# Moving the latent transposes ahead of the last v projection, with new PSUM banks and SBUF homes for the split latent operands

A Trainium2 kernel in raw Bass, reviewed for correctness before it was run.

## The reference

~~~python
import jax, jax.numpy as jnp
from jax import lax
import numpy as np
D_MODEL = 1024
BATCH = 1
SEQ = 512
DEPTH = 1
CHUNK = 64
MIX_WIDTH = D_MODEL
GM_WIDTH = MIX_WIDTH // 2
GM_BLOCK = 128
GM_GROUPS = 4
GM_CH = GM_WIDTH // GM_GROUPS
MLA_HEADS = 8
QK_NOPE = 64
QK_ROPE = 32
QK_DIM = QK_NOPE + QK_ROPE
V_DIM = 64
MLA_WIDTH = MLA_HEADS * V_DIM
Q_LORA = 384
KV_LORA = 256
ROPE_THETA = 10000.0
Q_BLOCK = 128
IN_COLS = 2 * GM_WIDTH + Q_LORA + KV_LORA + QK_ROPE
N_EXPERTS = 64
TOP_K = 8
N_GROUPS = 8
TOPK_GROUPS = 4
EXPERT_FF = 256
SHARED_FF = 256
ROUTED_SCALE = 2.5
EXPERT_BLOCK = 8
EPS = 1e-6
kernel_name = "hybrid_gmlp_mla_moe_adaln_trunk"
def rms_norm(x, g):
    xf = x.astype(jnp.float32)
    y = xf * lax.rsqrt(jnp.mean(xf * xf, axis=-1, keepdims=True) + EPS)
    return (y * g.astype(jnp.float32)).astype(x.dtype)
def layer_norm(x, g, b):
    xf = x.astype(jnp.float32)
    mu = jnp.mean(xf, axis=-1, keepdims=True)
    xc = xf - mu
    y = xc * lax.rsqrt(jnp.mean(xc * xc, axis=-1, keepdims=True) + EPS)
    return (y * g.astype(jnp.float32) + b.astype(jnp.float32)).astype(x.dtype)
def rope_tables(positions):
    inv_freq = 1.0 / (ROPE_THETA ** (jnp.arange(0, QK_ROPE, 2, dtype=jnp.float32) / QK_ROPE))
    ang = positions.astype(jnp.float32)[..., None] * inv_freq
    return jnp.cos(ang)[:, :, None, :], jnp.sin(ang)[:, :, None, :]
def apply_rope(x, cos, sin):
    xf = x.astype(jnp.float32)
    x1, x2 = jnp.split(xf, 2, axis=-1)
    return jnp.concatenate([x1 * cos - x2 * sin, x1 * sin + x2 * cos], axis=-1).astype(x.dtype)
def gmlp_mixer(uv, ln_g, ln_b, w_s, b_s):
    B, S, _ = uv.shape
    uv = jax.nn.gelu(uv, approximate=False)
    u, v = jnp.split(uv, 2, axis=-1)
    v = v.reshape(B, S // GM_BLOCK, GM_BLOCK, GM_GROUPS, GM_CH)
    v = layer_norm(v, ln_g, ln_b)
    mask = jnp.tril(jnp.ones((GM_BLOCK, GM_BLOCK), dtype=w_s.dtype))
    ws = w_s * mask
    gate = jnp.einsum('gts,bnsgc->bntgc', ws, v) + b_s.T[:, :, None]
    return u * gate.reshape(B, S, GM_WIDTH)
def chunk_causal_attention(q, k, v):
    B, S, H, Dq = q.shape
    nb = S // Q_BLOCK
    scale = QK_DIM ** -0.5
    k_chunk = jnp.arange(S) // CHUNK
    qb = jnp.moveaxis(q.reshape(B, nb, Q_BLOCK, H, Dq), 1, 0)
    def block(args):
        q_blk, i = args
        q_chunk = (i * Q_BLOCK + jnp.arange(Q_BLOCK)) // CHUNK
        s = jnp.einsum('bqhd,bkhd->bhqk', q_blk, k).astype(jnp.float32) * scale
        allowed = k_chunk[None, :] <= q_chunk[:, None]
        s = jnp.where(allowed, s, -jnp.inf)
        p = jax.nn.softmax(s, axis=-1).astype(v.dtype)
        return jnp.einsum('bhqk,bkhd->bqhd', p, v)
    out = lax.map(block, (qb, jnp.arange(nb)))
    return jnp.moveaxis(out, 0, 1).reshape(B, S, H, v.shape[-1])
def mla_mixer(q_lat, kv_lat, k_pe, cos, sin, q_a_g, w_q_up, kv_a_g, w_kv_up, q_norm_g, k_norm_g):
    B, S, _ = q_lat.shape
    q = (rms_norm(q_lat, q_a_g) @ w_q_up).reshape(B, S, MLA_HEADS, QK_DIM)
    kv = (rms_norm(kv_lat, kv_a_g) @ w_kv_up).reshape(B, S, MLA_HEADS, QK_NOPE + V_DIM)
    k_nope, v = kv[..., :QK_NOPE], kv[..., QK_NOPE:]
    k_pe_h = jnp.broadcast_to(k_pe[:, :, None, :], (B, S, MLA_HEADS, QK_ROPE))
    k = jnp.concatenate([k_nope, k_pe_h], axis=-1)
    q = rms_norm(q, q_norm_g)
    k = rms_norm(k, k_norm_g)
    q = jnp.concatenate([q[..., :QK_NOPE], apply_rope(q[..., QK_NOPE:], cos, sin)], axis=-1)
    k = jnp.concatenate([k[..., :QK_NOPE], apply_rope(k[..., QK_NOPE:], cos, sin)], axis=-1)
    out = chunk_causal_attention(q, k, v)
    return out.reshape(B, S, MLA_WIDTH)
def moe_ffn(h, w_router, router_bias, w_gate, w_up, w_down, ws_gate, ws_up, ws_down):
    B, S, D = h.shape
    t = h.reshape(-1, D)
    n_tok = t.shape[0]
    scores = jax.nn.sigmoid((t @ w_router).astype(jnp.float32))
    biased = scores + router_bias.astype(jnp.float32)
    grp = biased.reshape(n_tok, N_GROUPS, N_EXPERTS // N_GROUPS)
    grp_score = jnp.sum(lax.top_k(grp, 2)[0], axis=-1)
    _, gidx = lax.top_k(grp_score, TOPK_GROUPS)
    gmask = jnp.sum(jax.nn.one_hot(gidx, N_GROUPS, dtype=jnp.float32), axis=-2)
    emask = jnp.repeat(gmask, N_EXPERTS // N_GROUPS, axis=-1) > 0
    _, eidx = lax.top_k(jnp.where(emask, biased, -jnp.inf), TOP_K)
    w = jnp.take_along_axis(scores, eidx, axis=-1)
    w = w / jnp.sum(w, axis=-1, keepdims=True) * ROUTED_SCALE
    combine = jnp.sum(jax.nn.one_hot(eidx, N_EXPERTS, dtype=jnp.float32) * w[..., None], axis=1)
    combine = combine.astype(t.dtype)
    routed = jnp.zeros_like(t)
    for e0 in range(0, N_EXPERTS, EXPERT_BLOCK):
        sl = slice(e0, e0 + EXPERT_BLOCK)
        hg = jnp.einsum('nd,edf->nef', t, w_gate[sl])
        hu = jnp.einsum('nd,edf->nef', t, w_up[sl])
        hw = jax.nn.silu(hg) * hu * combine[:, sl, None]
        routed = routed + jnp.einsum('nef,efd->nd', hw, w_down[sl])
    shared = (jax.nn.silu(t @ ws_gate) * (t @ ws_up)) @ ws_down
    return (routed + shared).reshape(B, S, D)
def setup_inputs(seed: int = 0) -> dict:
    key = jax.random.key(seed)
    ks = jax.random.split(key, 32)
    L, D = DEPTH, D_MODEL
    def nrm(k, shape, scale):
        return jax.random.normal(k, shape, dtype=jnp.float32) * scale
    def gain(k, shape):
        return 1.0 + 0.02 * jax.random.normal(k, shape, dtype=jnp.float32)
    offset = jax.random.randint(ks[2], (BATCH, 1), 0, 256, dtype=jnp.int32) * CHUNK
    positions = offset + jnp.arange(SEQ, dtype=jnp.int32)[None, :]
    return {
        "x": nrm(ks[0], (BATCH, SEQ, D), 1.0),
        "c": nrm(ks[1], (BATCH, D), 1.0),
        "positions": positions,
        "norm_mix_g": gain(ks[3], (L, D)),
        "norm_ffn_g": gain(ks[4], (L, D)),
        "w_ada": nrm(ks[5], (L, D, 6 * D), 0.5 * D ** -0.5),
        "b_ada": nrm(ks[6], (L, 6 * D), 0.02),
        "w_in": nrm(ks[7], (L, D, IN_COLS), D ** -0.5),
        "gm_ln_g": gain(ks[8], (L, GM_GROUPS, GM_CH)),
        "gm_ln_b": nrm(ks[9], (L, GM_GROUPS, GM_CH), 0.02),
        "gm_ws": nrm(ks[10], (L, GM_GROUPS, GM_BLOCK, GM_BLOCK), GM_BLOCK ** -0.5),
        "gm_bs": gain(ks[11], (L, GM_GROUPS, GM_BLOCK)),
        "q_a_g": gain(ks[12], (L, Q_LORA)),
        "w_q_up": nrm(ks[13], (L, Q_LORA, MLA_HEADS * QK_DIM), Q_LORA ** -0.5),
        "kv_a_g": gain(ks[14], (L, KV_LORA)),
        "w_kv_up": nrm(ks[15], (L, KV_LORA, MLA_HEADS * (QK_NOPE + V_DIM)), KV_LORA ** -0.5),
        "q_norm_g": gain(ks[16], (L, QK_DIM)),
        "k_norm_g": gain(ks[17], (L, QK_DIM)),
        "out_norm_g": gain(ks[18], (L, MIX_WIDTH)),
        "w_out": nrm(ks[19], (L, MIX_WIDTH, D), MIX_WIDTH ** -0.5),
        "w_router": nrm(ks[20], (L, D, N_EXPERTS), D ** -0.5),
        "router_bias": nrm(ks[21], (L, N_EXPERTS), 0.01),
        "w_exp_gate": nrm(ks[22], (L, N_EXPERTS, D, EXPERT_FF), D ** -0.5),
        "w_exp_up": nrm(ks[23], (L, N_EXPERTS, D, EXPERT_FF), D ** -0.5),
        "w_exp_down": nrm(ks[24], (L, N_EXPERTS, EXPERT_FF, D), EXPERT_FF ** -0.5),
        "w_sh_gate": nrm(ks[25], (L, D, SHARED_FF), D ** -0.5),
        "w_sh_up": nrm(ks[26], (L, D, SHARED_FF), D ** -0.5),
        "w_sh_down": nrm(ks[27], (L, SHARED_FF, D), SHARED_FF ** -0.5),
    }
def reference(x, c, positions, norm_mix_g, norm_ffn_g, w_ada, b_ada, w_in,
              gm_ln_g, gm_ln_b, gm_ws, gm_bs, q_a_g, w_q_up, kv_a_g, w_kv_up,
              q_norm_g, k_norm_g, out_norm_g, w_out, w_router, router_bias,
              w_exp_gate, w_exp_up, w_exp_down, w_sh_gate, w_sh_up, w_sh_down):
    cos, sin = rope_tables(positions)
    c_act = jax.nn.silu(c)
    o1 = 2 * GM_WIDTH
    o2 = o1 + Q_LORA
    o3 = o2 + KV_LORA
    for l in range(DEPTH):
        mod = c_act @ w_ada[l] + b_ada[l]
        sh1, sc1, g1, sh2, sc2, g2 = [m[:, None, :] for m in jnp.split(mod, 6, axis=-1)]
        h = rms_norm(x, norm_mix_g[l]) * (1.0 + sc1) + sh1
        proj = h @ w_in[l]
        gm_out = gmlp_mixer(proj[..., :o1], gm_ln_g[l], gm_ln_b[l], gm_ws[l], gm_bs[l])
        mla_out = mla_mixer(proj[..., o1:o2], proj[..., o2:o3], proj[..., o3:], cos, sin,
                            q_a_g[l], w_q_up[l], kv_a_g[l], w_kv_up[l], q_norm_g[l], k_norm_g[l])
        mixed = jnp.concatenate([rms_norm(gm_out, out_norm_g[l, :GM_WIDTH]),
                                 rms_norm(mla_out, out_norm_g[l, GM_WIDTH:])], axis=-1)
        x = x + g1 * (mixed @ w_out[l])
        h = rms_norm(x, norm_ffn_g[l]) * (1.0 + sc2) + sh2
        x = x + g2 * moe_ffn(h, w_router[l], router_bias[l], w_exp_gate[l], w_exp_up[l],
                             w_exp_down[l], w_sh_gate[l], w_sh_up[l], w_sh_down[l])
    return x
_drawn_inputs = setup_inputs
def setup_inputs(seed=0):
    import zlib
    import numpy as np
    out = dict(_drawn_inputs(seed))
    spreads = {}
    factors = {'norm_mix_g': 4.232,
     'gm_ln_g': 27.906,
     'gm_ln_b': 32.392,
     'gm_bs': 23.117,
     'q_a_g': 8.0,
     'kv_a_g': 4.703,
     'q_norm_g': 5.923,
     'k_norm_g': 8.0,
     'out_norm_g': 3.948,
     'norm_ffn_g': 2.926}
    for name, (base, spread) in spreads.items():
        noise = np.random.default_rng([zlib.crc32(name.encode()), seed]).standard_normal(out[name].shape)
        drawn = base * np.exp(spread * noise) if base else spread * noise
        out[name] = __import__('jax').numpy.asarray(drawn.astype(out[name].dtype))
    for name, factor in factors.items():
        out[name] = (out[name] * factor).astype(out[name].dtype)
    return out
~~~

## The kernel before

This version passed the check below.

Parts that the change does not touch are left out, as marked.

~~~python
from contextlib import ExitStack
import numpy as np
import concourse.bass as bass
from concourse import mybir
F32 = mybir.dt.float32
F32R = mybir.dt.float32r
I32 = mybir.dt.int32
ALU = mybir.AluOpType
ACT = mybir.ActivationFunctionType
AX = mybir.AxisListType
P = 128
KB = 1024
BIG = 8192.0
LAST = 1024.0
NEG = -1.0e30
EPS = 1e-6
CHUNK = 64
TOP_K = 8
N_GROUPS = 8
TOPK_GROUPS = 4
ROUTED_SCALE = 2.5
ROPE_THETA = 10000.0
TWO_PI = (6.28125, 0.00193500518798828125, float(2 * np.pi - 6.28125 - 0.00193500518798828125))
PI_BELOW = 3.1415925
MAGIC = 1.5 * 2.0 ** 23
def trunk_kernel(nc, a, out):
    S, D = a["x"].shape[1:]
    T = S // P
    C = D // P
    GW = a["gm_ln_g"].shape[1] * a["gm_ln_g"].shape[2]
    GG, GB = a["gm_ws"].shape[1:3]
    QL, KL = a["q_a_g"].shape[1], a["kv_a_g"].shape[1]
    QC, KC = QL // P, KL // P
    QD = a["q_norm_g"].shape[1]
    H = a["w_q_up"].shape[2] // QD
    KVD = a["w_kv_up"].shape[2] // H
    VD = (D - GW) // H
    NOPE = KVD - VD
    ROPE = QD - NOPE
    RH = ROPE // 2
    IN = a["w_in"].shape[2]
    LAT = IN - 2 * GW
    NE, _, FF = a["w_exp_gate"].shape[1:]
    FC = FF // P
    EG = NE // N_GROUPS
    BANK = 512
    ADA = a["w_ada"].shape[2] // BANK
    ADA_FIRST = 4
    HK = C // 2
    MAXX = 32
    NSMALL = 9
    scale = float(QD) ** -0.5
    inv_freq = (1.0 / (np.float32(ROPE_THETA) ** (np.arange(0, ROPE, 2, dtype=np.float32) / np.float32(ROPE)))).astype(np.float32)
    h2_dram = nc.dram_tensor("h2_rows", [S, D + NE], F32).ap()
    out_rows = out.rearrange("b s d -> (b s) d")
    with ExitStack() as ctx:
        SLAB = 207 * KB
        ctx.enter_context(nc.sbuf_tensor("slab", [P, SLAB // 4], F32))
        base = nc.sbuf_base - SLAB
        def at(name, kb, shape, dt=F32):
            return nc.alloc_sbuf_tensor_at(name, shape, dt, offset=base + int(kb * KB))
        def sem(name):
            return ctx.enter_context(nc.semaphore(name))
        bank = [ctx.enter_context(nc.psum_tensor(f"bank{i}", [P, BANK], F32)) for i in range(8)]
# ... lines 65 to 69 left out
        w_lat = at("w_lat_sb", 72, [P, C, LAT])
        ada_w = [at(f"ada_w{i}", kb, [P, C, BANK]) for i, kb in enumerate((94, 110, 40))]
        h = at("h_sb", 126, [P, T, D])
        hT = at("hT", 143, [P, C, S])
        first_w = [at(f"first_w{i}", kb, [P, HK, D]) for i, kb in enumerate((94, 110, 167, 40))]
        acc_sh1 = at("acc_sh1", 159, [P, D])
        acc_g1 = at("acc_g1", 28, [P, D])
        bias0 = [at(f"bias0_{i}", kb, [P, BANK]) for i, kb in enumerate((163, 165, 16))]
        u = at("u_sb", 16, [P, T, GW])
        v = at("v_sb", 167, [P, T, GW])
        vn = at("vn_sb", 175, [P, T, GW])
        lat = at("lat_sb", 175, [P, T, LAT])
        w_q = at("w_q_sb", 126, [P, QC, H * QD])
        w_kv = at("w_kv_sb", 135, [P, KC, H * KVD])
        q = at("q_sb", 96, [P, T, H, QD])
        k = at("k_sb", 108, [P, T, H, QD])
        sq = [at(f"sq_sb{i}", 6 * i, [P, 2, H, QD]) for i in range(2)]
        rt = [[at(f"rope_t{s}_{i}", kb + 0.5 * i, [P, H, RH]) for i in range(4)] for s, kb in enumerate((12, 124))]
        turn = [[at(f"turn{s}_{i}", 14 + s + 0.25 * i, [P, T, RH]) for i in range(4)] for s in range(2)]
        vv = at("vv_sb", 72, [P, T, H, VD])
        qT = at("qT", 80, [P, H, S])
        kT = at("kT", 159, [P, H, S])
        w_q_high = at("w_q_high", 80, [P, QC, H * QD], F32R)
        w_q_low = at("w_q_low", 126, [P, QC, H * QD], F32R)
        w_kv_high = [at(f"w_kv_high{i}", kb, [P, H * KVD], F32R) for i, kb in enumerate((159, 89))]
        w_kv_low = at("w_kv_low", 135, [P, KC, H * KVD], F32R)
        latT_high = at("latT_high", 56, [P, QC + KC, S], F32R)
        latT_low = [at(f"latT_low{i}", kb, [P, S], F32R) for i, kb in enumerate((66, 68, 70, 163, 165))]
        assert (QC, KC) == (3, 2)
        NPB = 3
        NSB, NTB = 3, 2
        FILL = 3
        prob = [at(f"prob{i}", 112 + 2 * i, [P, S]) for i in range(NPB)]
        probT = [at(f"probT{i}", 118 + 2 * i, [P, S]) for i in range(NPB)]
        mixed = at("mixed", 0, [P, T, D])
        osq = at("osq", 124, [P, GW])
        w_out = at("w_out_sb", 40, [P, C, D])
        w_out_high = [at(f"w_out_high{i}", kb, [P, C // 4, D], F32R) for i, kb in enumerate((96, 104, 126, 134))]
        w_out_low = at("w_out_low", 40, [P, C, D], F32R)
        mixT_high = [at(f"mixT_high{i}", kb, [P, C, 2 * P], F32R) for i, kb in enumerate((143, 159))]
        mixT_low = [at(f"mixT_low{i}", kb, [P, C, 2 * P], F32R) for i, kb in enumerate((151, 167))]
        h2 = at("h2_sb", 80, [P, T, D])
        h2T = at("h2T", 112, [P, C, S])
        w_r = at("w_r_sb", 16, [P, C, NE])
        gffn = at("gffn", 175, [P, D])
        ws_g = at("ws_g", 159, [P, C, FF])
        ws_u = at("ws_u", 167, [P, C, FF])
        ws_d = at("ws_d", 175.5, [P, FC, D])
        sco = at("sco", 151, [P, T, NE])
        bia = at("bia", 152, [P, T, NE])
        rep = at("rep", 153, [P, T, NE])
        m8 = at("m8", 154, [P, T * N_GROUPS, 8])
# ... lines 122 to 137 left out
        HC = C // 2
        w_gu = [[at(f"w_gu{half}_{i}", 40 + 16 * half + 8 * i, [P, 2, HC, FF]) for i in range(2)] for half in range(2)]
        w_d = [at(f"w_d{i}", 72 + 8 * i, [P, FC, D]) for i in range(2)]
        gu_high = [at(f"gu_high{half}", kb, [P, 2, HC, FF], F32R) for half, kb in enumerate((16, 88))]
        gu_low = [at(f"gu_low{half}", kb, [P, 2, HC, FF], F32R) for half, kb in enumerate((24, 102))]
        d_high = at("d_high", 112, [P, FC, D], F32R)
        d_low = at("d_low", 120, [P, FC, D], F32R)
# ... lines 145 to 153 left out
        hwT_low = at("hwT_low", 184, [P, FC, P], F32R)
        xe = [at(f"xe{i}", kb, [P, D + NE]) for i, kb in enumerate((141.75, 146, 167, 171.25))]
        keys = at("keys", 155, [P, 2, 2, NE])
        left = at("left", 156, [P, 2 * P])
# ... lines 158 to 249 left out
        gu_low_ok = [sem("gu_low0_ok"), sem("gu_low1_ok")]
        (d_high_ok, d_low_ok, xe_high_ok, xe_low_ok, hwT_high_ok, hwT_low_ok, gu_mm0, st_y, bias_zero, wup_high_ok, wup_ok, latT_low_ok, wout_high_ok, wout_ok, mixT_high_ok, mixT_low_ok) = (sem(n) for n in (
            "d_high_ok", "d_low_ok", "xe_high_ok", "xe_low_ok", "hwT_high_ok", "hwT_low_ok", "gu_mm0", "st_y", "bias_zero", "wup_high_ok", "wup_ok", "latT_low_ok", "wout_high_ok", "wout_ok", "mixT_high_ok", "mixT_low_ok"))
        (oh_ok, idx_mm, idx_ok, xeT_tr, gu_mm, silu_ok, hw_ok, hwT_tr, d_mm,
         oute_ok, st_x, posx_ok) = (sem(n) for n in (
            "oh_ok", "idx_mm", "idx_ok", "xeT_tr", "gu_mm", "silu_ok", "hw_ok", "hwT_tr", "d_mm",
            "oute_ok", "st_x", "posx_ok"))
        def num(E, d=0):
            m, r = E
            return r + d if m is None else m * 4 + (r + d)
        def pairs(E, d=0):
            m, r = E
            return r // 2 + 1 + d if m is None else m * 2 + (r // 2 + 1 + d)
        def fours(E):
            m, r = E
            return r // 4 + 1 if m is None else m + (r // 4 + 1)
        def after(E, d):
            return E[0], E[1] + d
# ... lines 268 to 277 left out
        HEAD = 4
# ... lines 279 to 286 left out
        def extra_blocks(eng, step):
            eng.wait_ge(list_ok, 2)
            n = eng.value_load(nextra[0:1, 0:1], min_val=0, max_val=MAXX)
            with eng.If(n > 0):
                with eng.Fori(0, n) as i:
                    step(i)
            return n
        def ada_buffer(j):
            n = j - ADA_FIRST
            return n % 3, 32 * (n // 3 + 1) + 16
        def shared_banks(t):
            return ((3, 2), (3, 2), (4, 5), (4, 5))[t]
        x_dram = a["x"].rearrange("b (t p) d -> p (b t) d", p=P)
        w_ada_v = a["w_ada"][0].rearrange("(p c) n -> p c n", c=C)
        def bcast(ap, n):
            return ap.rearrange("l n -> (l n)").unsqueeze(0).to_broadcast([P, n])
        lat_cuts = [(n0, min(n0 + BANK, LAT)) for n0 in range(0, LAT, BANK)]
        NL = len(lat_cuts)
        V0 = T * NL
        U0 = V0 + T
        NI = T * H
        EXTRA0 = NE // 2
        HW = HC // 2
        ups = [(w_q_high[:], w_q_low[:], w_q[:])] + [(w_kv_high[c][:], w_kv_low[:, c], w_kv[:, c]) for c in range(KC)]
        MIXED = ((0, 1), (0, 0), (1, 0), (1, 1), (2, 0), (2, 1), (3, 0), (3, 1))
        MIXED_BANK = (FILL, FILL, FILL, FILL, FILL, 4, 5, 6)
        MIXED_AT = {2 * H + 1 + 2 * n: n for n in range(4)}
        OUT_BANKS = ((0, 1), (2, 7), (4, 5))
        GATE_AT = {H // 2 + g: g for g in range(GG)}
        block = ctx.enter_context(nc.Block())
        @block.sync
        def _(sp):
            sp.dma_start(cT[:], a["c"].rearrange("b (p c) -> p (b c)", c=C)).then_inc(ld["c"], 16)
            w_in_v = a["w_in"][0].rearrange("(p c) n -> p c n", c=C)
            for n in range(ADA_FIRST):
                s, k0 = divmod(n, 2)
                src = w_ada_v[:, k0 * HK:(k0 + 1) * HK, s * D:(s + 1) * D]
                if n < ADA_FIRST - 1:
                    sp.dma_start(first_w[n][:], src).then_inc(ld_first[n], 16)
                else:
                    for c in range(0, HK, 2):
                        sp.dma_start(first_w[n][:, c:c + 2], src[:, c:c + 2]).then_inc(ld_first[n + c // 2], 16)
                if n == 0:
                    sp.dma_start(x[:], x_dram).then_inc(ld["x"], 16)
            sp.dma_start(w_lat[:], w_in_v[:, :, 2 * GW:]).then_inc(ld["wlat"], 16)
            sp.wait_ge(bias_zero, 1)
            for j in range(ADA_FIRST, ADA):
                i, _ = ada_buffer(j)
                sp.wait_ge(ada_dve, (1, 2, 4)[i] if j < ADA_FIRST + 3 else j - 2)
                sp.dma_start(ada_w[i][:], w_ada_v[:, :, j * BANK:(j + 1) * BANK]).then_inc(ld_ada[i], 16)
                sp.dma_start(bias0[i][0:1, :], a["b_ada"][:, j * BANK:(j + 1) * BANK]).then_inc(ld_ada[i], 16)
                if j == ADA_FIRST + 2:
                    sp.dma_start(w_v[:], w_in_v[:, :, GW:2 * GW]).then_inc(ld["wv"], 16)
                if j == ADA_FIRST + 4:
                    sp.wait_ge(hT_tr, 2 * T)
                    sp.dma_start(w_q[:], a["w_q_up"][0].rearrange("(p c) n -> p c n", c=QC)).then_inc(ld["wq"], 16)
                    sp.dma_start(w_kv[:], a["w_kv_up"][0].rearrange("(p c) n -> p c n", c=KC)).then_inc(ld["wq"], 16)
            sp.wait_ge(ada_dve, ADA)
            sp.dma_start(w_u[:], w_in_v[:, :, 0:GW]).then_inc(ld["wu"], 16)
            w_out_v = a["w_out"][0].rearrange("(c p) n -> p c n", p=P)
# ... lines 347 to 353 left out
            for t in range(T):
                sp.wait_ge(mixT_tr, 2 * t + 2)
                sp.wait_ge(oss_ok, t + 1)
                sp.dma_start(x[:, t], x_dram[:, t]).then_inc(ld["x"] if t < 2 else ld_x2, 16)
            for t in range(T - 1):
                sp.wait_ge(h2_ok, t + 1)
# ... lines 360 to 366 left out
            def load_gate_up(e, i, half):
                for m, w in enumerate(("w_exp_gate", "w_exp_up")):
                    src = a[w][0, bass.ds(e, 1)].rearrange("o (p c) n -> p (o c) n", c=C)[:, half * HC:(half + 1) * HC, :]
                    sp.dma_start(w_gu[half][i][:, m], src).then_inc(ld_gu[half][i], 16)
            def load_down(e, i):
                src = a["w_exp_down"][0, bass.ds(e, 1)].rearrange("o (p c) n -> p (o c) n", c=FC)
                for j in range(FC):
                    sp.dma_start(w_d[i][:, j], src[:, j]).then_inc(ld_d[i], 16)
            def down_step(E):
                wait(sp, d_low_ok, num(E, -1))
# ... lines 377 to 402 left out
        def _(pool):
            pool.memset(ones[:], 1.0).then_inc(consts, 1)
            pool.memset(epsc[:], EPS).then_inc(consts, 1)
            pool.wait_ge(consts, 2)
            pool.affine_select(out=ident[:], in_=ones[:], compare_op=ALU.is_equal, fill=0.0, base=0, pattern=[[-1, P]], channel_multiplier=1).then_inc(consts, 1)
            pool.iota(tok[:], pattern=[[P, T]], base=0, channel_multiplier=1, allow_small_or_imprecise_dtypes=True).then_inc(consts, 1)
            for i in range(RH):
# ... lines 410 to 422 left out
            for t in range(T):
                pool.wait_ge(proj_ok, (t + 1) * NL)
                if t == 0:
                    pool.wait_ge(ada_dve, ADA)
                pool.tensor_copy(k[:, t, :, NOPE:QD], lat[:, t, QL + KL:LAT].unsqueeze(1).to_broadcast([P, H, ROPE])).then_inc(kpe_ok, 1)
            pool.wait_ge(v_ok, 1)
            pool.wait_ge(ld["small"], 16 * NSMALL)
            pool.wait_ge(mod_ok, 2)
            for n, i in enumerate((2, 3, 0, 1)):
# ... lines 432 to 443 left out
                pool.wait_ge(wout_high_ok, n + 1)
                pool.tensor_tensor(w_out_low[:, part_of], w_out[:, part_of], w_out_high[i][:].bitcast(F32), ALU.subtract).then_inc(wout_ok, 1)
            pool.wait_ge(selm_ok, 1)
            pool.affine_select(out=flip[:], in_=ones[:], compare_op=ALU.is_equal, fill=0.0, base=1 - P, pattern=[[1, P]], channel_multiplier=1).then_inc(flip_set, 1)
# ... lines 448 to 492 left out
        def _(pe):
            def three_passes(dst, xh, xl, wh, wl, start, stop):
                pe.matmul(dst, xh, wh, start=start, stop=False)
                pe.matmul(dst, xh, wl, start=False, stop=False)
                return pe.matmul(dst, xl, wh, start=False, stop=stop)
            def column_sums(s):
                acc_s = (acc_sh1, acc_g1)[s]
# ... lines 500 to 509 left out
            def h_transposes(t):
                pe.wait_ge(h_ok, t + 1)
                for half in range(2):
# ... lines 513 to 515 left out
                    for c4 in range(4):
                        last = pe.transpose(bank[4 + i % 4][:, c4 * P:(c4 + 1) * P], h[:, t, half * 4 + c4::C], ident[:])
                    last.then_inc(hT_tr, 1)
            def projection(i, t, w, n0, n1):
                if i >= 4:
                    pe.wait_ge(proj_ok, i - 3)
                for c in range(C):
                    if i == 0:
                        pe.wait_ge(hT_ok, c + 1)
                    last = pe.matmul(bank[2 + i % 4][:, 0:n1 - n0], hT[:, c, t * P:(t + 1) * P], w[:, c, n0:n1], start=(c == 0), stop=(c == C - 1))
                last.then_inc(proj_mm, 1)
            pe.wait_ge(consts, 3)
            h_transposes(0)
            h_transposes(1)
            column_sums(0)
            h_transposes(2)
            h_transposes(3)
            column_sums(1)
            pe.wait_ge(ld["wlat"], 16)
            pe.wait_ge(hT_raw, 2 * T)
            for t in range(T):
                for m, (n0, n1) in enumerate(lat_cuts):
                    projection(t * NL + m, t, w_lat, n0, n1)
                    if t and m == 0:
                        ada_sum(ADA_FIRST + t - 1)
                if t == 2:
                    pe.wait_ge(consts, 11)
                    for g in range(GG):
                        last = pe.transpose(bank[6][:, g * GB:(g + 1) * GB], ws_low[:, g, :], ident[:])
                    last.then_inc(wsT_tr, 1)
            ada_sum(ADA_FIRST + T - 1)
            pe.wait_ge(ld["wv"], 16)
            for t in range(T):
                projection(V0 + t, t, w_v, 0, GW)
                ada_sum(ADA_FIRST + T + t)
            pe.wait_ge(latn_ok, 1)
            pe.wait_ge(proj_ok, V0 + T)
            for c in range(QC + KC):
                for t in range(T):
                    src = lat[:, t, c:QL:QC] if c < QC else lat[:, t, QL + c - QC:QL + KL:KC]
                    last = pe.transpose(bank[2 + c][:, t * P:(t + 1) * P], src, ident[:])
                last.then_inc(latT_tr, 1)
            pe.wait_ge(wup_ok, 1 + KC)
            pe.wait_ge(latT_low_ok, QC + KC)
            pe.wait_ge(mod_ok, ADA - ADA_FIRST)
            pe.wait_ge(wsT_ok, 1)
            HQ, HV = H // 2 * QD, H // 2 * KVD
            for t in range(T):
                for m in range(4):
                    i = 4 * t + m
                    if i >= 8:
                        pe.wait_ge(up_ok, i - 7)
                    c0, cn, n0, n1 = (0, QC, m * HQ, (m + 1) * HQ) if m < 2 else (QC, KC, (m - 2) * HV, (m - 1) * HV)
                    tokens = slice(t * P, (t + 1) * P)
                    for c in range(cn):
                        wh, wl = (w_q_high[:, c, n0:n1], w_q_low[:, c, n0:n1]) if m < 2 else (w_kv_high[c][:, n0:n1], w_kv_low[:, c, n0:n1])
                        last = three_passes(bank[i % 8][:, 0:n1 - n0], latT_high[:, c0 + c, tokens], latT_low[c0 + c][:, tokens], wh, wl, c == 0, c == cn - 1)
                    last.then_inc(up_mm, 1)
            def head_transposes(t):
                for j, (src, half) in enumerate(((q, 0), (q, 1), (k, 0), (k, 1))):
                    n = 4 * t + j
                    if j % 2 == 0:
                        pe.wait_ge(qk_ok, 2 * t + j // 2 + 1)
                    if t < 2:
                        pe.wait_ge(up_ok, 4 * t + 9 + j)
                    else:
                        pe.wait_ge(qkT_ok, n - 3)
                    for hh in range(4):
                        last = pe.transpose(bank[j if t == 0 else 4 + j][0:QD, hh * P:(hh + 1) * P], src[:, t, half * 4 + hh, :], ident[:])
                    last.then_inc(qkT_tr, 1)
            def u_part(t, c):
                if c == 0:
                    if t == 0:
                        pe.wait_ge(ld["wu"], 16)
                        pe.wait_ge(qkT_ok, 4)
                    else:
                        pe.wait_ge(proj_ok, U0 + t)
                ins = pe.matmul(bank[FILL][:, 0:GW], hT[:, c, t * P:(t + 1) * P], w_u[:, c, :], start=(c == 0), stop=(c == C - 1))
                if c == C - 1:
                    ins.then_inc(proj_mm, 1)
            def gate(g):
                if g == 0:
                    pe.wait_ge(proj_ok, U0 + T)
                    pe.wait_ge(v_ok, 1)
                else:
                    pe.wait_ge(gate_ok, g)
                pe.matmul(bank[FILL][:], ws_raw[:, g, :], vn[:, :, g * P:(g + 1) * P], start=True, stop=True).then_inc(gate_mm, 1)
            def mixed_transposes(n):
# ... lines 604 to 610 left out
                for c4 in range(4):
                    c = half * 4 + c4
                    last = pe.transpose(bank[MIXED_BANK[n]][:, c4 * P:(c4 + 1) * P], mixed[:, t, c * P:(c + 1) * P], ident[:])
                last.then_inc(mixT_tr, 1)
            head_transposes(0)
# ... lines 616 to 632 left out
            def prob_transposes(i):
                t, hd = divmod(i, H)
                pe.wait_ge(exp_ok, i + 1)
                if i >= NTB:
                    pe.wait_ge(pT_ok, i - NTB + 1)
                for kb in range(t + 1):
                    last = pe.transpose(bank[FILL + 1 + i % NTB][:, kb * P:(kb + 1) * P], prob[i % NPB][:, kb * P:(kb + 1) * P], ident[:])
                last.then_inc(pT_tr, 1)
            def weighted_values(i):
                t, hd = divmod(i, H)
                pe.wait_ge(pT_ok, i + 1)
                if hd == 0 and t >= 2:
                    pe.wait_ge(o_ok, t - 1)
                for kb in range(t + 1):
                    last = pe.matmul(bank[6 + t % 2][:, hd * VD:(hd + 1) * VD], probT[i % NPB][:, kb * P:(kb + 1) * P], vv[:, kb, hd, :], start=(kb == 0), stop=(kb == t))
                last.then_inc(av_mm, 1)
# ... lines 649 to 788 left out
            pe.wait_ge(found_ok, 1)
            pe.transpose(bank[1][:, 0:P], found[:], ident[:]).then_inc(found_tr, 1)
            pe.wait_ge(foundT_ok, 1)
            pe.wait_ge(flip_set, 1)
# ... lines 793 to 833 left out
        def _(act):
# ... lines 835 to 839 left out
            act.activation(cact[:], cT[:], ACT.Silu).then_inc(silu_c, 1)
            def copy_mod(j):
                act.wait_ge(ada_mm, j - ADA_FIRST + 1)
                act.copy(mod[:, j // 2, j % 2 * BANK:(j % 2 + 1) * BANK], bank[j % 2][:]).then_inc(mod_ok, 1)
# ... lines 844 to 848 left out
            act.wait_ge(consts, 2)
            act.activation(ss[:], ss[:], ACT.Sqrt, bias=epsc[:], scale=1.0 / D).then_inc(std_ok, 1)
            act.wait_ge(rs_ok, 1)
            def normed(t):
                act.activation(h[:, t], x[:, t], ACT.Copy, scale=ss[:, t:t + 1]).then_inc(h_ok, 1)
            def hT_copy(t):
                for half in range(2):
# ... lines 856 to 868 left out
            def load_smalls():
                act.dma_start(ws_raw[:], a["gm_ws"].rearrange("l g t s -> t (l g) s")).then_inc(ld["ws"], 16)
                smalls = [
                    (ln_g[:], bcast(a["gm_ln_g"].rearrange("l g c -> l (g c)"), GW)),
                    (ln_b[:], bcast(a["gm_ln_b"].rearrange("l g c -> l (g c)"), GW)),
                    (bsT[:], a["gm_bs"].rearrange("l g t -> t (l g)")),
                    (qa_g[:], a["q_a_g"].rearrange("l (p c) -> p (l c)", c=QC)),
                    (kva_g[:], a["kv_a_g"].rearrange("l (p c) -> p (l c)", c=KC)),
                    (qn_g[:], bcast(a["q_norm_g"], QD)),
                    (kn_g[:], bcast(a["k_norm_g"], QD)),
# ... lines 879 to 881 left out
                assert len(smalls) == NSMALL
                for dst, src in smalls:
                    act.dma_start(dst, src, allow_slow_non_contiguous=True).then_inc(ld["small"], 16)
            for t in range(T):
                for m, (n0, n1) in enumerate(lat_cuts):
                    i = t * NL + m
                    act.wait_ge(proj_mm, i + 1)
                    act.copy(lat[:, t, n0:n1], bank[2 + i % 4][:, 0:n1 - n0]).then_inc(proj_ok, 1)
                    if t and m == 0:
                        copy_mod(ADA_FIRST + t - 1)
                if t == 0:
                    load_smalls()
            copy_mod(ADA_FIRST + T - 1)
            act.wait_ge(stats_ok, 1)
            act.activation(latss[:, :, 0], latss[:, :, 0], ACT.Sqrt, bias=epsc[:], scale=1.0 / QL).then_inc(lstd_ok, 1)
            act.activation(latss[:, :, 1], latss[:, :, 1], ACT.Sqrt, bias=epsc[:], scale=1.0 / KL).then_inc(lstd_ok, 1)
            act.wait_ge(lrstd_ok, 1)
            for t in range(T):
                for s, (n0, n1) in enumerate(((0, QL), (QL, QL + KL))):
                    last = act.activation(lat[:, t, n0:n1], lat[:, t, n0:n1], ACT.Copy, scale=latss[:, t, s:s + 1])
            last.then_inc(latn_ok, 1)
            act.wait_ge(ld["wq"], 32)
            act.wait_ge(proj_mm, V0)
            for high, _, whole in ups:
                act.copy(high, whole).then_inc(wup_high_ok, 1)
            def gelu(dst, i, t):
                act.wait_ge(proj_mm, i + 1)
                act.activation(dst[:, t, :], bank[2 + i % 4][:, 0:GW], ACT.Gelu).then_inc(proj_ok, 1)
            for t in range(T):
                gelu(v, V0 + t, t)
                copy_mod(ADA_FIRST + T + t)
            for c in range(QC + KC):
                act.wait_ge(latT_tr, c + 1)
                gain = qa_g[:, c:c + 1] if c < QC else kva_g[:, c - QC:c - QC + 1]
                if c == 0:
                    act.wait_ge(ld["small"], 16 * NSMALL)
                    act.wait_ge(ada_dve, ADA)
                act.activation(latT_high[:, c, :], bank[2 + c][:], ACT.Copy, scale=gain).then_inc(latT_ok, 1)
            act.wait_ge(vstats_ok, 1)
            act.activation(lnmv[:, :, 1], lnmv[:, :, 1], ACT.Sqrt, bias=epsc[:]).then_inc(vstd_ok, 1)
            def qk_std(t):
                act.wait_ge(ssq_ok, 2 * t + 2)
                act.activation(qkss[:, :, t, :], qkss[:, :, t, :], ACT.Sqrt, bias=epsc[:], scale=1.0 / QD).then_inc(qstd_ok, 1)
            act.wait_ge(kpe_ok, T)
            HH = H // 2
            for t in range(T):
                for m in range(4):
                    i = 4 * t + m
                    act.wait_ge(up_mm, i + 1)
                    if m < 2:
                        act.copy(q[:, t, m * HH:(m + 1) * HH, :], bank[i % 8][:, 0:HH * QD].rearrange("p (h d) -> p h d", h=HH)).then_inc(up_ok, 1)
                    else:
                        src = bank[i % 8][:].rearrange("p (h d) -> p h d", h=HH)
                        act.copy(k[:, t, (m - 2) * HH:(m - 1) * HH, 0:NOPE], src[:, :, 0:NOPE])
                        act.copy(vv[:, t, (m - 2) * HH:(m - 1) * HH, :], src[:, :, NOPE:KVD]).then_inc(up_ok, 1)
                    if m == 1 and t in (1, 2):
                        qk_std(t - 1)
                for s, z in enumerate((q, k)):
                    if t >= 2:
                        act.wait_ge(ssq_ok, 2 * (t - 2) + s + 1)
                    act.wait_ge(up_ok, 4 * t + 2 * s + 2)
                    act.activation(sq[t % 2][:, s], z[:, t], ACT.Square).then_inc(sq_ok, 1)
            qk_std(2)
            def head_copies(t):
                for j in range(4):
                    half = j % 2
                    act.wait_ge(qkT_tr, 4 * t + j + 1)
                    act.copy((qT, kT)[j // 2][0:QD, half * 4:half * 4 + 4, t * P:(t + 1) * P], bank[j if t == 0 else 4 + j][0:QD, :].rearrange("p (h n) -> p h n", h=4)).then_inc(qkT_ok, 1)
            head_copies(0)
            head_copies(1)
            qk_std(3)
            act.wait_ge(proj_mm, U0 + 1)
            act.activation(u[:, 0], bank[FILL][:, 0:GW], ACT.Gelu).then_inc(proj_ok, 1)
            def u_copy(t):
                act.wait_ge(proj_mm, U0 + t + 1)
                act.copy(u[:, t], bank[FILL][:, 0:GW]).then_inc(proj_ok, 1)
            head_copies(2)
            u_copy(1)
            head_copies(3)
            u_copy(2)
            u_copy(3)
            act.wait_ge(proj_ok, U0 + T)
            act.activation(u[:, 1:T], u[:, 1:T], ACT.Gelu).then_inc(u_ok, 1)
            def mixed_high(n):
# ... lines 966 to 990 left out
            act.wait_ge(oss_ok, T)
            act.activation(oss[:], oss[:], ACT.Sqrt, bias=epsc[:], scale=1.0 / GW).then_inc(ostd_ok, 1)
            def std2(t):
                act.wait_ge(ss2_ok, t + 1)
                act.activation(ss[:, t:t + 1], ss[:, t:t + 1], ACT.Sqrt, bias=epsc[:], scale=1.0 / D).then_inc(std2_ok, 1)
            for t in range(T - 1):
                std2(t)
# ... lines 998 to 1107 left out
        def _(dve):
# ... lines 1109 to 1174 left out
            def lat_sums(t):
                dve.wait_ge(proj_ok, NL * (t + 1))
                link(dve.tensor_tensor_reduce(lsq[:, 0:QL], lat[:, t, 0:QL], lat[:, t, 0:QL], 1.0, 0.0, ALU.mult, ALU.add, latss[:, t, 0:1]))
                last = dve.tensor_tensor_reduce(lsq[:, 0:KL], lat[:, t, QL:QL + KL], lat[:, t, QL:QL + KL], 1.0, 0.0, ALU.mult, ALU.add, latss[:, t, 1:2])
                if t < T - 1:
                    link(last)
                else:
                    last.then_inc(stats_ok, 1)
            ada_block(ADA_FIRST)
            for t in range(T):
                ada_block(ADA_FIRST + 1 + t)
                lat_sums(t)
                if t == 2:
                    dve.wait_ge(wsT_tr, 1)
                    dve.tensor_copy(ws_raw[:], bank[6][:].rearrange("p (g n) -> p g n", g=GG)).then_inc(wsT_ok, 1)
            dve.wait_ge(lstd_ok, 2)
            dve.reciprocal(latss[:], latss[:]).then_inc(lrstd_ok, 1)
            for j in range(ADA_FIRST + T + 1, ADA):
                ada_block(j)
            for i, (high, low, whole) in enumerate(ups):
                dve.wait_ge(wup_high_ok, i + 1)
                dve.tensor_tensor(low, whole, high.bitcast(F32), ALU.subtract).then_inc(wup_ok, 1)
            def v_sums(t):
                dve.wait_ge(proj_ok, V0 + t + 1)
                for g in range(GG):
                    last = dve.bn_stats(lnst[:, t * GG + g, :], v[:, t, g * P:(g + 1) * P])
                link(last)
                for g in range(GG):
                    last = dve.bn_aggr(lnmv[:, t * GG + g, :], lnst[:, t * GG + g, :])
                return last
            for t in range(T - 1):
                v_sums(t)
            for c in range(QC + KC):
                dve.wait_ge(latT_ok, c + 1)
                gain = qa_g[:, c:c + 1] if c < QC else kva_g[:, c - QC:c - QC + 1]
                dve.scalar_tensor_tensor(latT_low[c][:], bank[2 + c][:], gain, latT_high[:, c, :].bitcast(F32), ALU.mult, ALU.subtract).then_inc(latT_low_ok, 1)
            v_sums(T - 1).then_inc(vstats_ok, 1)
            dve.wait_ge(ld["small"], 16 * NSMALL)
            dve.wait_ge(trig_ok, 2)
            link(dve.tensor_scalar(qn_g[:], qn_g[:], scale, None, ALU.mult))
            for s, gain in enumerate((qn_g, kn_g)):
                for i, (wave, r0) in enumerate(((cos, NOPE), (sin, NOPE + RH), (sin, NOPE), (cos, NOPE + RH))):
                    dve.tensor_tensor(turn[s][i][:], wave[:], gain[:, r0:r0 + RH].unsqueeze(1).to_broadcast([P, T, RH]), ALU.mult)
            link(dve.tensor_tensor(qn_g[:, 0:NOPE], qn_g[:, 0:NOPE], kn_g[:, 0:NOPE], ALU.mult))
            dve.wait_ge(vstd_ok, 1)
            link(dve.reciprocal(lnmv[:, :, 1], lnmv[:, :, 1]))
            dve.wait_ge(kpe_ok, T)
            for t in range(T):
                for g in range(GG):
                    s = t * GG + g
                    last = dve.tensor_scalar(vn[:, t, g * P:(g + 1) * P], v[:, t, g * P:(g + 1) * P], lnmv[:, s, 0:1], lnmv[:, s, 1:2], ALU.subtract, ALU.mult)
            link(last)
            def normed_turned(t):
                for s in range(2):
                    dve.wait_ge(sq_ok, 2 * t + s + 1)
                    dve.tensor_reduce(qkss[:, s, t, :], sq[t % 2][:, s], AX.X, ALU.add).then_inc(ssq_ok, 1)
                dve.wait_ge(qstd_ok, t + 1)
                link(dve.reciprocal(qkss[:, :, t, :], qkss[:, :, t, :]))
                for s, z in enumerate((q, k)):
                    last = dve.tensor_tensor(z[:, t], z[:, t], qkss[:, s, t, :].unsqueeze(2).to_broadcast([P, H, QD]), ALU.mult)
                link(last)
                dve.tensor_tensor(q[:, t, :, 0:NOPE], q[:, t, :, 0:NOPE], qn_g[:, 0:NOPE].unsqueeze(1).to_broadcast([P, H, NOPE]), ALU.mult)
                for s, z in enumerate((q, k)):
                    z1, z2 = z[:, t, :, NOPE:NOPE + RH], z[:, t, :, NOPE + RH:QD]
                    for i, part in enumerate((z1, z2, z1, z2)):
                        last = dve.tensor_tensor(rt[s][i][:], part, turn[s][i][:, t].unsqueeze(1).to_broadcast([P, H, RH]), ALU.mult)
                    link(last)
                    dve.tensor_tensor(z1, rt[s][0][:], rt[s][1][:], ALU.subtract)
                    dve.tensor_tensor(z2, rt[s][2][:], rt[s][3][:], ALU.add).then_inc(qk_ok, 1)
            for t in range(T):
# ... lines 1245 to 1272 left out
            def mixed_low(n):
                t, half = MIXED[n]
                dve.wait_ge(mixT_high_ok, n + 1)
                part = (slice(None), slice(half * 4, half * 4 + 4), slice(t % 2 * P, (t % 2 + 1) * P))
                dve.tensor_tensor(mixT_low[t // 2][part], bank[MIXED_BANK[n]][:].rearrange("p (c n) -> p c n", c=4), mixT_high[t // 2][part].bitcast(F32), ALU.subtract).then_inc(mixT_low_ok, 1)
            for i in range(NI):
                row_max(i)
# ... lines 1280 to 1292 left out
            dve.wait_ge(ld["gffn"], 16)
            dve.wait_ge(mod_ok, ADA - ADA_FIRST)
            dve.scalar_tensor_tensor(mod[:, G2], mod[:, G2], 1.0, gffn[:], ALU.add, ALU.mult).then_inc(gains_ok, 1)
            dve.wait_ge(gains_ok, 2)
# ... lines 1297 to 1494 left out
            def extra(i):
                e = dve.value_load(list_i[0:1, bass.ds(i, 1)], min_val=0, max_val=NE - 1)
                n = i + NE
                dve.wait_ge(st_y, i * 16 + 16 * NE)
                dve.tensor_scalar(posx[:], posm[:, :, bass.ds(e, 1)].rearrange("p t o -> p (t o)"), list_f[:, bass.ds(i + MAXX, 1)], None, ALU.subtract).then_inc(posx_ok, 1)
                dve.wait_ge(posx_ok, i + 1)
                one_hot(posx[:].unsqueeze(2))
# ... lines 1502 to 1512 left out
def kernel(**inputs):
# ... lines 1514 to 1517 left out
    aps = {name: nc.dram_tensor(f"in_{name}", inputs[name].shape, mybir.dt.from_np(arrays[f"in_{name}"].dtype), kind="ExternalInput").ap() for name in inputs}
    out = nc.dram_tensor("out", inputs["x"].shape, F32, kind="ExternalOutput").ap()
# ... lines 1520 to 1523 left out
~~~

## The change

The change starts the latent transposes one projection earlier, so that the ScalarE and VectorE work of splitting the transposed latents into high and low float32r parts overlaps the last v projection and the last modulation sum. The transposes go to banks 2, 3, 4, 6 and 7, which leaves bank 5 to that projection. `latT_high` becomes five separate tiles, and both halves move to space that should be idle at that time. VectorE does its latent subtractions before the v statistics, so that the up projections can begin sooner.

~~~diff
--- before.py
+++ after.py
@@ -92,10 +92,10 @@
         w_q_high = at("w_q_high", 80, [P, QC, H * QD], F32R)
         w_q_low = at("w_q_low", 126, [P, QC, H * QD], F32R)
         w_kv_high = [at(f"w_kv_high{i}", kb, [P, H * KVD], F32R) for i, kb in enumerate((159, 89))]
         w_kv_low = at("w_kv_low", 135, [P, KC, H * KVD], F32R)
-        latT_high = at("latT_high", 56, [P, QC + KC, S], F32R)
-        latT_low = [at(f"latT_low{i}", kb, [P, S], F32R) for i, kb in enumerate((66, 68, 70, 163, 165))]
+        latT_high = [at(f"latT_high{i}", kb, [P, S], F32R) for i, kb in enumerate((16, 18, 20, 22, 120))]
+        latT_low = [at(f"latT_low{i}", kb, [P, S], F32R) for i, kb in enumerate((122, 94, 183, 163, 165))]
         assert (QC, KC) == (3, 2)
         NPB = 3
         NSB, NTB = 3, 2
         FILL = 3
@@ -307,8 +307,9 @@
         NI = T * H
         EXTRA0 = NE // 2
         HW = HC // 2
         ups = [(w_q_high[:], w_q_low[:], w_q[:])] + [(w_kv_high[c][:], w_kv_low[:, c], w_kv[:, c]) for c in range(KC)]
+        LAT_BANK = (2, 3, 4, 6, 7)
         MIXED = ((0, 1), (0, 0), (1, 0), (1, 1), (2, 0), (2, 1), (3, 0), (3, 1))
         MIXED_BANK = (FILL, FILL, FILL, FILL, FILL, 4, 5, 6)
         MIXED_AT = {2 * H + 1 + 2 * n: n for n in range(4)}
         OUT_BANKS = ((0, 1), (2, 7), (4, 5))
@@ -543,34 +544,39 @@
                     for g in range(GG):
                         last = pe.transpose(bank[6][:, g * GB:(g + 1) * GB], ws_low[:, g, :], ident[:])
                     last.then_inc(wsT_tr, 1)
             ada_sum(ADA_FIRST + T - 1)
+            def latent_transposes():
+                pe.wait_ge(latn_ok, 1)
+                pe.wait_ge(wsT_ok, 1)
+                pe.wait_ge(proj_ok, V0 + T - 1)
+                for c in range(QC + KC):
+                    for t in range(T):
+                        src = lat[:, t, c:QL:QC] if c < QC else lat[:, t, QL + c - QC:QL + KL:KC]
+                        last = pe.transpose(bank[LAT_BANK[c]][:, t * P:(t + 1) * P], src, ident[:])
+                    last.then_inc(latT_tr, 1)
             pe.wait_ge(ld["wv"], 16)
             for t in range(T):
+                if t == T - 1:
+                    latent_transposes()
                 projection(V0 + t, t, w_v, 0, GW)
                 ada_sum(ADA_FIRST + T + t)
-            pe.wait_ge(latn_ok, 1)
-            pe.wait_ge(proj_ok, V0 + T)
-            for c in range(QC + KC):
-                for t in range(T):
-                    src = lat[:, t, c:QL:QC] if c < QC else lat[:, t, QL + c - QC:QL + KL:KC]
-                    last = pe.transpose(bank[2 + c][:, t * P:(t + 1) * P], src, ident[:])
-                last.then_inc(latT_tr, 1)
             pe.wait_ge(wup_ok, 1 + KC)
             pe.wait_ge(latT_low_ok, QC + KC)
             pe.wait_ge(mod_ok, ADA - ADA_FIRST)
-            pe.wait_ge(wsT_ok, 1)
             HQ, HV = H // 2 * QD, H // 2 * KVD
             for t in range(T):
                 for m in range(4):
                     i = 4 * t + m
+                    if i == 5:
+                        pe.wait_ge(proj_ok, V0 + T)
                     if i >= 8:
                         pe.wait_ge(up_ok, i - 7)
                     c0, cn, n0, n1 = (0, QC, m * HQ, (m + 1) * HQ) if m < 2 else (QC, KC, (m - 2) * HV, (m - 1) * HV)
                     tokens = slice(t * P, (t + 1) * P)
                     for c in range(cn):
                         wh, wl = (w_q_high[:, c, n0:n1], w_q_low[:, c, n0:n1]) if m < 2 else (w_kv_high[c][:, n0:n1], w_kv_low[:, c, n0:n1])
-                        last = three_passes(bank[i % 8][:, 0:n1 - n0], latT_high[:, c0 + c, tokens], latT_low[c0 + c][:, tokens], wh, wl, c == 0, c == cn - 1)
+                        last = three_passes(bank[i % 8][:, 0:n1 - n0], latT_high[c0 + c][:, tokens], latT_low[c0 + c][:, tokens], wh, wl, c == 0, c == cn - 1)
                     last.then_inc(up_mm, 1)
             def head_transposes(t):
                 for j, (src, half) in enumerate(((q, 0), (q, 1), (k, 0), (k, 1))):
                     n = 4 * t + j
@@ -906,18 +912,20 @@
                 act.copy(high, whole).then_inc(wup_high_ok, 1)
             def gelu(dst, i, t):
                 act.wait_ge(proj_mm, i + 1)
                 act.activation(dst[:, t, :], bank[2 + i % 4][:, 0:GW], ACT.Gelu).then_inc(proj_ok, 1)
-            for t in range(T):
+            for t in range(T - 1):
                 gelu(v, V0 + t, t)
                 copy_mod(ADA_FIRST + T + t)
             for c in range(QC + KC):
                 act.wait_ge(latT_tr, c + 1)
                 gain = qa_g[:, c:c + 1] if c < QC else kva_g[:, c - QC:c - QC + 1]
                 if c == 0:
                     act.wait_ge(ld["small"], 16 * NSMALL)
                     act.wait_ge(ada_dve, ADA)
-                act.activation(latT_high[:, c, :], bank[2 + c][:], ACT.Copy, scale=gain).then_inc(latT_ok, 1)
+                act.activation(latT_high[c][:], bank[LAT_BANK[c]][:], ACT.Copy, scale=gain).then_inc(latT_ok, 1)
+            gelu(v, V0 + T - 1, T - 1)
+            copy_mod(ADA - 1)
             act.wait_ge(vstats_ok, 1)
             act.activation(lnmv[:, :, 1], lnmv[:, :, 1], ACT.Sqrt, bias=epsc[:]).then_inc(vstd_ok, 1)
             def qk_std(t):
                 act.wait_ge(ssq_ok, 2 * t + 2)
@@ -1201,14 +1209,14 @@
                 link(last)
                 for g in range(GG):
                     last = dve.bn_aggr(lnmv[:, t * GG + g, :], lnst[:, t * GG + g, :])
                 return last
-            for t in range(T - 1):
-                v_sums(t)
             for c in range(QC + KC):
                 dve.wait_ge(latT_ok, c + 1)
                 gain = qa_g[:, c:c + 1] if c < QC else kva_g[:, c - QC:c - QC + 1]
-                dve.scalar_tensor_tensor(latT_low[c][:], bank[2 + c][:], gain, latT_high[:, c, :].bitcast(F32), ALU.mult, ALU.subtract).then_inc(latT_low_ok, 1)
+                dve.scalar_tensor_tensor(latT_low[c][:], bank[LAT_BANK[c]][:], gain, latT_high[c][:].bitcast(F32), ALU.mult, ALU.subtract).then_inc(latT_low_ok, 1)
+            for t in range(T - 1):
+                v_sums(t)
             v_sums(T - 1).then_inc(vstats_ok, 1)
             dve.wait_ge(ld["small"], 16 * NSMALL)
             dve.wait_ge(trig_ok, 2)
             link(dve.tensor_scalar(qn_g[:], qn_g[:], scale, None, ALU.mult))
~~~

## The check

The check is the build for the chip, then a run in the instruction-level simulator with its race detector on. The run must end, and the outputs must be finite and agree with the reference within bounds. The ways it can end:

A. it passes
B. a data race: two accesses to the same memory (SBUF, PSUM or DRAM) that nothing orders, a PSUM bank conflict among them
C. a semaphore race: a wait that different increments can meet, or an increment or clear that is not ordered with a wait and can change what the wait sees
D. deadlock or hang: instructions wait on each other for ever, whether the build finds the cycle, the simulator stops, or the run times out
E. NaN or inf turns up in an output or on the way
F. wrong values: finite, but they differ from the reference by more than the check allows
G. a read of memory that was never written or still holds another tile's data, or an access out of bounds
H. the build refuses the kernel: no space, an operand or instruction that the hardware rules do not allow, or a check of the builder such as low-precision accumulation
I. the chip stops the program with an error

## The review, before the run

**PSUM banks.** The last v projection is i = 11, so it uses bank 2 + 11 % 4 = 5, which is not in `LAT_BANK = (2, 3, 4, 6, 7)`.
- Banks 2, 3 and 4 held v trips 0 to 2. `pe.wait_ge(proj_ok, V0 + T - 1)` is 11, which is eight latent copies plus three gelus, so they have been read.
- Bank 6 held the `ws_low` transposes, and `pe.wait_ge(wsT_ok, 1)` now comes first. Bank 7 was last used for hT, covered by `hT_raw`.
- The up projections reuse the latent banks after `latT_low_ok` 5, banks 0 and 1 after `mod_ok` 8, and bank 5 after `proj_ok` 12. This is safe.

**Counts and deadlock.** `proj_ok` still reaches 12 after v, in the same order. `copy_mod(ADA - 1)` is j = 11, the same as before. PE issues `ada_sum(10)` before the transposes and `ada_sum(11)` after them, and ScalarE follows the same order. `projection(11)` needs `proj_ok` 8, already met. VectorE's `v_sums(3)` waits for a gelu that ScalarE reaches without needing `vstats_ok`. No cycle is visible.

**New SBUF homes, in KB per partition.**
- 16–24 (`latT_high` 0–3): `bias0[2]` is at 16–18, and ScalarE waits `ada_dve` ADA first. `u` is written only after PE has passed the up projections. The accumulator that `ada_sum(11)` reads is not shown, so its place cannot be checked.
- 120–124: the tail of `ada_w[1]`, after `ada_dve` ADA. `k` ends at 120, `rt[1]` starts at 124, and `probT` is written later.
- 94–96: the head of `ada_w[0]`; `q` starts at 96. Safe.
- 163–167: the old places over `bias0`. Safe.
- 183–185 (`latT_low[2]`): this is the doubtful one.

**`latT_low[2]` against `lat`.** `lat` is `[P, T, LAT]` at 175 with LAT = 384 + 256 + 32 = 672. That is 4 × 672 × 4 = 10752 bytes, or 10.5 KB, so it occupies 175–185.5. `vn` ends at 183 but `lat` does not.

Row t = 3 starts at byte 179200 + 8064 = 187264. `latT_low[2]` covers bytes 187392 to 189440, which are columns 32 to 543 of `lat[:, 3]`.

The KV transposes for c = 3 and c = 4 read `lat[:, t, QL + c - QC:QL + KL:KC]`, columns 384 to 639. For t = 3, columns 384 to 543 lie under the new tile.

VectorE writes `latT_low[2]` after `dve.wait_ge(latT_ok, c + 1)`, that is 3. ScalarE's third increment follows `act.wait_ge(latT_tr, c + 1)`, also 3. PE increments `latT_tr` to 3 after the c = 2 group, before the c = 3 and c = 4 groups. PE waits for nothing between groups, and nothing makes VectorE wait for `latT_tr` 4 or 5. PE's reads of `lat[:, 3]` and VectorE's write are therefore unordered.

In practice PE probably finishes first, since two ScalarE copies and two VectorE passes come in between, so the values may well be right. That is timing, not a semaphore, and the race detector is on. The old homes (66–72 and 163–167) did not touch `lat`. Pool's rope copy reads columns 640 to 671, outside the tile.

**Layout and numerics.** Each per-c tile is `[P, S]`, indexed `[c0 + c][:, tokens]`, equivalent to the former slice. High, low and gain are computed as before. Each buffer is fully written before it is read.

**Least trust:** the 183 in the `latT_low` list, against the c = 3 and c = 4 transposes. A wait for `latT_tr` 5 before that write, or a home outside `lat`, would close it.

Chances: A 9%, B 84%, C 1%, D 2%, E 0.5%, F 2%, G 1%, H 0.5%, I 0%.

Forecast: B

## The result

The version failed with a data race.

~~~text
RaceCondition: Single-core race (core 0)
WRITE(latT_low2_109) without proper synchronization with prior op READ(lat_sb_71) which is PE instruction #163, but this WRITE is only synchronized with PE instructions through #159.
Prior Instruction I-1439 :  PE Matmult out=[dt.float32@bank6_set+384:[[512, 128], [1, 128]]] in=[dt.float32@ident_196_set:[[128, 128], [1, 128]], dt.float32@lat_sb_71_set+2400:[[2688, 128], [2, 128]]] start_tensor_calc=True stop_tensor_calc=True is_transpose=True tile_size=(128, 128) tile_position=(0, 0)  update:S[latT_tr]++1
Current Instruction I-4530 : DVE TensorScalarPtr wait:S[latT_ok]>=3 out=[dt.float32r@latT_low2_109_set:[[512, 128], [1, 512]]] in=[dt.float32@bank4_set:[[512, 128], [1, 512]], dt.float32@qa_g_225_set+2:[[3, 128], [1, 1]], dt.float32@latT_high2_104_set:[[512, 128], [1, 512]]] op0=AluOpType.mult reverse0=False op1=AluOpType.subtract reverse1=False apply_transpose=False is_tensor_scalar_addr=False is_scalar_tensor_tensor=True is_tensor_tensor_scan=False negate_second_output=False  update:S[latT_low_ok]++1
~~~

## The repair

A later version passed the same check. Against the failing version:

~~~diff
--- before.py
+++ after.py
@@ -88,19 +88,19 @@
         turn = [[at(f"turn{s}_{i}", 14 + s + 0.25 * i, [P, T, RH]) for i in range(4)] for s in range(2)]
         vv = at("vv_sb", 72, [P, T, H, VD])
         qT = at("qT", 80, [P, H, S])
         kT = at("kT", 159, [P, H, S])
         w_q_high = at("w_q_high", 80, [P, QC, H * QD], F32R)
         w_q_low = at("w_q_low", 126, [P, QC, H * QD], F32R)
         w_kv_high = [at(f"w_kv_high{i}", kb, [P, H * KVD], F32R) for i, kb in enumerate((159, 89))]
         w_kv_low = at("w_kv_low", 135, [P, KC, H * KVD], F32R)
         latT_high = [at(f"latT_high{i}", kb, [P, S], F32R) for i, kb in enumerate((16, 18, 20, 22, 120))]
-        latT_low = [at(f"latT_low{i}", kb, [P, S], F32R) for i, kb in enumerate((122, 94, 183, 163, 165))]
+        latT_low = [at(f"latT_low{i}", kb, [P, S], F32R) for i, kb in enumerate((122, 94, 163, 165, 183))]
         assert (QC, KC) == (3, 2)
         NPB = 3
         NSB, NTB = 3, 2
         FILL = 3
         prob = [at(f"prob{i}", 112 + 2 * i, [P, S]) for i in range(NPB)]
         probT = [at(f"probT{i}", 118 + 2 * i, [P, S]) for i in range(NPB)]
         mixed = at("mixed", 0, [P, T, D])
         osq = at("osq", 124, [P, GW])
         w_out = at("w_out_sb", 40, [P, C, D])
~~~

## Why

The fault is one address in the new list: `latT_low = [... enumerate((122, 94, 183, 163, 165))]`. It gives `latT_low[2]` the bytes from 183 to 185 KB while `lat` still owns them.

**The overlap.** `lat` is `[P, T, LAT]` at 175 KB, and LAT is 672, the row stride of 2688 elements in the message divided by T = 4. It therefore ends at 185.5 KB.
- Row t = 3 starts at 179200 + 3 × 2688 = 187264 bytes.
- `latT_low[2]` covers bytes 187392 to 189440, which are columns 32 to 543 of `lat[:, 3]`.

**The order of events.**
1. In `latent_transposes` PE runs five groups of four transposes. Each group ends with `last.then_inc(latT_tr, 1)`, and PE waits for nothing between groups.
2. ScalarE waits `latT_tr` for c + 1, then increments `latT_ok`.
3. VectorE waits `latT_ok` for c + 1, then writes `latT_low[c]`.

For c = 2 the chain reaches back only to the third group. The c = 3 and c = 4 groups read columns 384 to 639 of `lat`. For t = 3, the columns from 384 to 543 lie under the tile that VectorE is free to write.

**The message fits exactly.**
- The read starts at `lat_sb_71_set+2400`. That is 3 × 672 + 384, so t = 3 and column QL, with step 2 = KC. It goes to `bank6_set+384`, and bank 6 is `LAT_BANK[3]`. This is c = 3, t = 3.
- The write carries `wait:S[latT_ok]>=3` and reads `bank4_set` and `qa_g_225_set+2`, so it is c = 2.
- The write is ordered only through PE #159. The four transposes of c = 3 follow as #160 to #163, and #163 is the instruction named.

**The repair.** It changes only the order of the same five addresses: `(122, 94, 163, 165, 183)`. The tile at 183 KB is now `latT_low[4]`. VectorE writes it after `latT_ok` reaches 5, which needs `latT_tr` 5, the increment on the last transpose of the last group. Every transpose that reads `lat` then lies behind that wait, so the overlap remains but is ordered.

This cures the fault and does not merely quiet the check: a dependency that was absent now exists through semaphores already in the code. Indices 2 and 3 move to 163 and 165 KB, which do not overlap `lat`. No other line shown differs, so banks, waits and engine order are unchanged.

The repaired version also puts `latT_low` at 163 and 165 KB one step earlier than the failing one, and it passed. The other new homes, 16 to 24, 94 and 120 to 124 KB, are the same in both.

**Not settled.** The tool reports a single pair. The c = 4, t = 3 transpose reads under the same tile and, by the code, was equally unordered, but no message names it. Whether the failing version's values were wrong is not shown.

## On a chip

The fault could do harm on a chip: if VectorE reached its c = 2 subtraction before PE had read `lat[:, 3]` for c = 3 or c = 4, the KV latents of that row in columns 384 to 543 that were still unread would be replaced by low parts and no error is shown that would flag it. The overview page of the Trainium skill says that engines run independently and that unsynchronised access to the same memory is a real hazard. How often PE would lose that race is not shown.

## The review in hindsight

The review was right in letter, place and cause. What decided it was not stopping at the end of `vn`: it worked out the size of `lat`, found that it "occupies 175–185.5", turned the overlap into columns 32 to 543 of `lat[:, 3]`, and compared `latT_ok` 3 with the transposes of c = 3 and c = 4.

Two smaller steps were loose. The remark that "two ScalarE copies and two VectorE passes come in between" overstates the slack that is assured. If ScalarE and VectorE keep pace, only ScalarE's c = 2 copy has to run between the third `latT_tr` increment and the bad write.

And "163–167: the old places over `bias0`. Safe." argues from an unchanged address. The write had moved in time, since it can now come before `ada_sum(ADA - 1)`, which PE issues after the transposes. The lines that would show what that sum reads are left out, so the entry should have stayed open like the one for 16–24. The repaired version writes there even earlier and passed.

The two cures it offered, a longer wait or another home, would by the code also remove this race, the second if the new home is free at that time. The actual repair needed no new wait and no new space: it gave the overlapping address to the last index.

## What to carry to other kernels

When a buffer gets a hand-placed address, compute the last byte of every older tile near it, using the full shape, and do not judge by the neighbour that happens to end there. When one producer loop releases its results group by group, a consumer's wait for group c by itself orders it only against that loop's reads up to group c, so an output placed over the producer's source must be free of everything that later groups still read. If the space has to overlap the source, check that the output placed there is written after the increment of the last group that reads those bytes, as in the repair, and that every other access to those bytes, by any engine, is ordered with that write too.
